# A change to a kernel

A Trainium2 kernel in raw Bass for eight cores. Each change is traced through the code before it is run; then its result is given, and at the end why.

## The inputs

From the reference program:

~~~python
D_MODEL = 2048
BATCH = 4
SEQ = 2048
DEPTH = 1
DEC_BATCH = 128
DEC_SEQ = 1
PAST_LEN = 16384
D_MIX = D_MODEL
D_GDN = D_MIX // 2
D_POOL = D_MIX - D_GDN
GDN_HEAD_DIM = 128
GDN_HEADS = D_GDN // GDN_HEAD_DIM
D_QKV = 3 * D_GDN
CONV_W = 4
CHUNK = 64
POOL_WINDOWS = (2, 4, 8, 16)
POOL_GROUPS = len(POOL_WINDOWS)
POOL_GROUP_DIM = D_POOL // POOL_GROUPS
POOL_BUF = max(POOL_WINDOWS) - 1
D_FF = 4 * D_MODEL
N_IN = D_QKV + D_GDN + 2 * GDN_HEADS + D_POOL
EPS = 1e-6
def setup_inputs(seed: int = 0) -> dict:
    key = jax.random.key(seed)
    ks = jax.random.split(key, 20)
    f32 = jnp.float32
    nrm = lambda k, shape, scale: jax.random.normal(k, shape, f32) * scale
    gain = lambda k, n: 1.0 + 0.05 * jax.random.normal(k, (DEPTH, n), f32)
    return {
        "x_prompt": nrm(ks[0], (BATCH, SEQ, D_MODEL), 1.0),
        "x_sample": nrm(ks[1], (DEC_BATCH, DEC_SEQ, D_MODEL), 1.0),
        "state_gdn": nrm(ks[2], (DEPTH, DEC_BATCH, GDN_HEADS, GDN_HEAD_DIM, GDN_HEAD_DIM), 0.1),
        "state_conv": nrm(ks[3], (DEPTH, DEC_BATCH, CONV_W - 1, D_QKV), 1.0),
        "state_pool": nrm(ks[4], (DEPTH, DEC_BATCH, POOL_BUF, D_POOL), 1.0),
        "norm_pre_mix": gain(ks[5], D_MODEL),
        "w_in": nrm(ks[6], (DEPTH, D_MODEL, N_IN), D_MODEL ** -0.5),
        "conv_w": nrm(ks[7], (DEPTH, CONV_W, D_QKV), CONV_W ** -0.5),
        "a_log": jnp.log(jax.random.uniform(ks[8], (DEPTH, GDN_HEADS), f32, 1.0, 16.0)),
        "dt_bias": nrm(ks[9], (DEPTH, GDN_HEADS), 0.1),
        "norm_gdn_out": gain(ks[10], GDN_HEAD_DIM),
        "w_pool": nrm(ks[11], (DEPTH, POOL_GROUPS, POOL_GROUP_DIM, POOL_GROUP_DIM), POOL_GROUP_DIM ** -0.5),
        "pool_scale": 1.0 + 0.1 * jax.random.normal(ks[12], (DEPTH, D_POOL), f32),
        "w_out": nrm(ks[13], (DEPTH, D_MIX, D_MODEL), D_MIX ** -0.5),
        "norm_post_mix": gain(ks[14], D_MODEL),
        "norm_pre_mlp": gain(ks[15], D_MODEL),
        "w_up": nrm(ks[16], (DEPTH, D_MODEL, D_FF), D_MODEL ** -0.5),
        "w_down": nrm(ks[17], (DEPTH, D_FF, D_MODEL), D_FF ** -0.5),
        "norm_post_mlp": gain(ks[18], D_MODEL),
    }
~~~

## The kernel

This version passes the check below. Parts that the changes do not touch are left out, as marked.

~~~python
from contextlib import ExitStack
import numpy as np
import concourse.bass as bass
import concourse.mybir as mybir
from concourse.bass_utils import run_bass_kernel_spmd
F32 = mybir.dt.float32
BF16 = mybir.dt.bfloat16
AF = mybir.ActivationFunctionType
ALU = mybir.AluOpType
D = 2048
NIN = 5136
TP = 1024
# ... lines 13 to 19 left out
UB = ((0, 347), (347, 347), (694, 346))
# ... lines 21 to 34 left out
KQVN = {"q": 0, "k": 1, "v": 2}
# ... lines 36 to 39 left out
DV_A = ["A"] + ["Z%d" % l for l in LEV] + ["kd"]
DV_B = ["A"] + ["Z%d" % l for l in LEV] + ["kd", "intra"]
# ... lines 42 to 67 left out
SV = ([x + str(h) + str(q) for h in H2 for x, q4 in (("x", 3), ("a", 5)) for q in range(q4)]
      + ["z%d%d%d" % (a, q, x) for a in H2 for q in H2 for x in H2]
      + ["m0", "m1", "sil", "sq", "nrm", "qs", "gd0", "gd1", "eb", "qk", "qkc", "kq0", "kq1", "ks", "dl0", "dl1", "dl2", "os0", "qk2", "os1", "osq",
         "rso", "os2", "os3", "mix", "dt0", "dt1"] + ["p%d%d" % (g, x) for g in range(4) for x in H2] + ["ke0", "ke1"])
SA = ["e0", "e1", "e2", "l0", "l1", "b0", "b1", "eg", "r0", "r1"] + ["pl%d" % k for k in range(8)]
SP = (["x%d%d" % (h, q) for h in H2 for q in range(3)] + ["z%d%d" % (a, q) for a in H2 for q in H2] + ["sq", "gd", "qk"]
      + ["S%d" % t for t in range(TS)] + ["os", "t0", "t1", "pl"])
sv_ = lambda name: SV.index(name) + 1
# ... lines 76 to 79 left out
class Plan:
    def __init__(self):
        self.items, self.units, self.banks = [], [], []
        self.last = {}
        self.rot = {}
        self.n = dict(cv=0, v=0, kk=0, raw=0, u=0, pp=0, tr=0)
        self.acc_user = {}
    def take(self, ph, sem, cnt):
        prev = self.last.get(ph)
        self.last[ph] = (sem, cnt)
        return prev
    def unit(self, kind, c0):
        self.units.append(dict(kind=kind, c0=c0, end=None))
        return len(self.units) - 1
    def wbank(self, u, low, high, sem, cnt, **kw):
        k = self.rot.get((low, high), 0)
        self.rot[(low, high)] = k + 1
        ph = low + k % (high - low)
        b = dict(idx=len(self.banks), unit=u, ph=ph, prev=self.take(ph, sem, cnt), **kw)
        self.banks.append(b)
        if u is not None:
            self.units[u]["end"] = b["idx"] + 1
        return b
    def proj(self, kind, h, part, bi, u, j):
        t0, n = BLK[bi]
        s = dict(kind=kind, h=h, part=part, bi=bi, t0=t0, n=n, unit=u, j=j, smp=16 if (part == 1 and bi == 2) else 0,
                 halo=0 if kind == "gate" else (16 if kind == "u" else 4), first=(h % 4 == 0 and bi == 0))
        c = self.n
        if kind in KQVN:
# ... lines 109 to 111 left out
            s["acc_free"] = self.acc_user.get(s["cv"] % 4)
# ... lines 113 to 119 left out
        elif kind == "gate":
# ... lines 121 to 127 left out
        if s["smp"] and kind != "gate":
            c["raw"] += 1
        s["bank"], s["done"] = len(self.banks), done
        self.banks.append(dict(idx=s["bank"], unit=u))
        self.units[u]["end"] = s["bank"] + 1
        return s
    def assign(self):
        k, odd = 0, 0
        for x in self.items:
            if x[0] == "nt":
                g = 2 * x[1] + x[2]
                if x[1] < 8:
                    x[3].append((3 + g % 4, ("x_hT", g - 3) if g >= 4 else None))
                else:
                    x[3].append((6, ("x_hT", g) if g > 16 else ("ab_dv", 6)))
            elif x[0] == "pq" and x[2] == 0:
# ... lines 144 to 150 left out
            elif x[0] == "pp":
                x[1]["prev"] = self.take(2, "pp_ac", x[1]["k"] + 1)
    def blocks(self, lst):
        out, todo = [], {}
        for b, spec in enumerate(lst + [None] * 5):
            if spec is not None:
                (kind, h, part, bi, u, j, new, done) = spec
                s = self.proj(kind, h, part, bi, u, j)
                s["new"] = new
                steps = {}
                if kind in KQVN:
                    steps = {"pc1": (1, 0), "pc2": (1, 1), "pc3": (1, 2), "ps0": (1, 3), "ps1": (2, 0), "ps2": (2, 1), "pm": (2, 2)}
                elif kind == "gate":
                    steps = {"ps0": (1, 0), "ps1": (1, 1), "ps2": (1, 2), "pm": (1, 2)}
                if kind == "k":
                    steps.update(pn0=(2, 3), pn1=(3, 1), pn2=(3, 2), pn3=(3, 3), pn4=(4, 0))
                for x, (db, q) in steps.items():
                    todo.setdefault((b + db, q), []).append((x, s))
            for qi in range(4):
                if spec is not None:
                    out.append(("pq", s, qi))
                out += todo.pop((b, qi), [])
            if spec is not None:
                if done:
                    out.append(("w", u))
                if kind == "u" and j == 1:
                    for dch in H2:
                        todo.setdefault((b + 1, 1 + 2 * dch), []).append(("pp", dict(g=h // 2, bi=bi, k=c2(self, "pp", 1), u=s["u"], dch=dch)))
                out.append(("slot", b))
        return out
    def units_of(self, kind, part, hs, c0, order="block"):
        us = [self.unit("w_in", c0 + h * 128) for h in hs[::2]]
        seq = [(ui, j, bi) for ui in range(len(us)) for j in H2 for bi in range(3)]
        if order == "block":
            seq = [(ui, j, bi) for bi in range(3) for ui in range(len(us)) for j in H2]
        if kind == "u":
            seq = [(ui, j, bi) for ui in range(len(us)) for bi in range(3) for j in H2]
        out = []
        for i, (ui, j, bi) in enumerate(seq):
            out.append((kind, hs[2 * ui + j], part, bi, us[ui], j, all(x[0] != ui for x in seq[:i]), all(x[0] != ui for x in seq[i + 1:])))
        return out
    def chunk(self, n):
        main = n >= 16
        lane = 3 + n % 2
        bank = lambda sem, cnt: (lane, self.take(lane, sem, cnt))
        gd, ga = "gd%d" % (n % 2), "ga%d" % (n % 2)
        n1 = [("gK", n) + bank(gd, V_(n, "A")), ("gI", n) + bank(ga, A_(n, "IL"))]
        n2 = []
        for l in LEV:
            (n1 if l < 3 else n2).append(("gW", n) + bank(ga, A_(n, "W%d" % l)) + (l,))
            (n1 if l < 3 else n2).append(("gZ", n) + bank(gd, V_(n, "Z%d" % l)) + (l,))
        n2 += [("gk", n), ("gD", n) + bank(gd, V_(n, "kd"))]
        if main:
            n2.append(("gQ", n) + bank(gd, V_(n, "intra")))
        if n + 2 < 32:
            n2.append(("gf", n + 2))
        return n1, n2
    def chain(self, n):
        main = n >= 16
        bank = lambda sem, cnt: (5, self.take(5, sem, cnt))
        c = [("gX", n) + bank("ca", CA_(n, "X")), ("gy", n) + bank("ca", CA_(n, "y")), ("gS", n) + bank("cd", CD_(n, "S"))]
        if main:
            c.append(("go", n, 6, self.take(6, "cd", CD_(n, "Fin"))))
        c.append(("gB", n))
        if main:
            c += [("gR", n) + bank("ca", CA_(n, "Ln")), ("gF", n)]
        return c
def c2(pl, k, n):
# ... lines 219 to 224 stand in the diff
    pos, acc = [0] * len(lists), [0.0] * len(lists)
    while any(pos[k] < len(l) for k, l in enumerate(lists)):
        k = min((k for k, l in enumerate(lists) if pos[k] < len(l)), key=lambda k: acc[k] / tot[k])
        x = lists[k][pos[k]]
        out.append(x)
# ... lines 230 to 247 stand in the diff
        out, b = [], 0
        for x in items:
            if lo <= b < hi:
                out.append(x)
            if x[0] == "slot":
                b += 1
        return out
    def pre(t, last):
        return ntile(t) + ([("x", t + 2), ("na", t + 2)] if t + 2 < last else [])
    second = {}
    W_Q, W_K, W_V, W_G, W_U = 0, 1024, 2048, 3072, 4112
    G0, G1 = [0, 1, 2, 3], [4, 5, 6, 7]
    it += [("x", 0), ("x", 1), ("na", 0), ("na", 1), ("w", None)]
    allb = pl.blocks(pl.units_of("k", 0, G0, W_K)
                     + pl.units_of("v", 0, G0, W_V) + pl.units_of("k", 0, G1, W_K) + pl.units_of("v", 0, G1, W_V)
                     + pl.units_of("k", 1, G0, W_K) + pl.units_of("v", 1, G0, W_V) + pl.units_of("q", 1, G0, W_Q)
                     + pl.units_of("gate", 1, G0, W_G) + pl.units_of("k", 1, G1, W_K) + pl.units_of("v", 1, G1, W_V) + pl.units_of("q", 1, G1, W_Q)
                     + pl.units_of("gate", 1, G1, W_G) + pl.units_of("u", 1, list(range(8)), W_U))
    for t in range(3):
        it += pre(t, 8)
    it += weave(slots(allb, 0, 4), pre(3, 8) + pre(4, 8) + pre(5, 8))
# ... lines 269 to 297 stand in the diff
    for ph in range(8):
        pl.last[ph] = None
    wo = [pl.unit("w_out", (x // 2, x % 2)) for x in range(3)]
    for p, n4 in [(p, n4) for n4 in range(4) for p in H2] + [(p, n4) for p in range(2, 9) for n4 in range(4)]:
        t = MID[p]
        b = pl.wbank(wo[min(2 * n4 + 1, 2)] if n4 < 2 else None, 2, 8, "o_ev", len(out) + 1)
        if n4 == 0:
            pl.units[wo[0]]["end"] = b["idx"] + 1
        out.append(dict(bank=b["idx"], n4=n4, t=t, p=p, i=len(out)))
        if t == 8 and n4 == 3:
            for q in range(4):
                comb.append(dict(bank=pl.wbank(None, 2, 8, "z_cb", len(comb) + 1)["idx"], q=q))
    def comb4(low):
        for q in range(4):
            comb.append(dict(bank=pl.wbank(None, low, 8, "z_cb", len(comb) + 1)["idx"], q=q))
    for G in range(8):
        us = [pl.unit("w_up", G * 1024 + k * 256) for k in range(4)]
        order = [(k, c0, n, j) for k in range(4) for j in H2 for c0, n in UB]
        if G == 0:
            order = [(k, c0, n, j) for c0, n in UB for k in H2 for j in H2] + order[12:]
        seen = set()
        for k, c0, n, j in order:
            b = pl.wbank(us[k], 2 if G == 0 and k < 2 and c0 < 694 else 0, 8, "f_re", len(up) + 1)
            up.append(dict(bank=b["idx"], i=len(up), unit=us[k], G=G, fc=k * 2 + j, j=j, c0=c0, n=n, new=k not in seen))
            seen.add(k)
        if G < 7:
            for n4 in range(4):
                w = pl.unit("w_down", (G, n4))
                for i in range(9):
                    b = pl.wbank(w, 0, 8, "f_dn", len(down) + 1)
                    down.append(dict(bank=b["idx"], i=len(down), unit=w, G=G, n4=n4, t=i, new=(i == 0)))
        else:
            for i in (8, 0, 1, 2, 3, 4, 5, 6, 7):
                for n4 in (2, 3, 0, 1):
                    b = pl.wbank(None, 0, 8, "f_dn", len(down) + 1)
                    down.append(dict(bank=b["idx"], i=len(down), unit=None, G=G, n4=n4, t=i, new=False))
                if i == 0:
                    comb4(0)
    return pl, out, up, down, comb
def build_program():
# ... lines 338 to 365 left out
    NV, NK, NCV, NPP, NUB = PL.n["v"], PL.n["kk"], PL.n["cv"], PL.n["pp"], PL.n["u"]
    with ExitStack() as st:
        sb = lambda n, s, d: st.enter_context(nc.sbuf_tensor(n, s, d))
        SEM = {}
        def sem(n):
            SEM[n] = st.enter_context(nc.semaphore(n))
            return SEM[n]
        pb = [st.enter_context(nc.psum_tensor("pb%d" % i, [128, 512], F32)) for i in range(8)]
# ... lines 374 to 420 left out
        for lane in H2:
            Ep.append(a1f(512))
            o = off[0]
            Em.append(a1f(512))
            IL.append(arena1b[:, 2 * o:2 * o + 512])
            Wb.append(arena1b[:, 2 * o + 512:2 * o + 1024])
            for lst in (Eb, DTB, DTBs, At, kg, qg, kd, intra):
                lst.append(a1b(512))
        Xb, yb, osq, qsq = (a1b(512) for _ in range(4))
        rsw, rg = a1f(512), a1f(512)
        acc = [a1f(400) for _ in range(4)]
# ... lines 432 to 434 left out
        assert off[0] <= 25152, off[0]
        uraw, uA, uB = [acc[0], acc[1]], rs, rk
        uw = [[acc[2 + k].bitcast(BF16)[:, x * 400:(x + 1) * 400] for x in H2] for k in H2]
# ... lines 438 to 457 left out
        assert o <= 6144, o
# ... lines 459 to 471 left out
        nrm = arena1[:, 18688:20736]
# ... lines 473 to 490 left out
        gp, ga, gd, gq, ge, fa, fo, gk = ([sem(x + "0"), sem(x + "1")] for x in ("gp", "ga", "gd", "gq", "ge", "fa", "fo", "gk"))
        cp, ca, cd, co, wp_d = sem("cp"), sem("ca"), sem("cd"), sem("co"), sem("wp_d")
        t_pe, t_dv, t_tl, t_out = sem("t_pe"), sem("t_dv"), sem("t_tl"), sem("t_out")
        s_p, s_v, s_a, dl_d = sem("s_p"), sem("s_v"), sem("s_a"), sem("dl_d")
# ... lines 495 to 512 left out
        V_END = sv_("ke1")
# ... lines 514 to 519 left out
        W_OUT0 = [i for i, u in enumerate(UNITS) if u["kind"] == "w_out"][0]
        def wo_tile(x):
            return wbuf[(W_OUT0 + x) % NW] if x < 3 else wox[x - 3]
        def w_tile(s):
            if s["unit"] is not None:
# ... lines 525 to 528 left out
        for it in ITEMS:
            if it[0] == "pq" and it[2] == 3:
                s = it[1]
                key = (s["kind"], s["part"], s["h"] // 4, s["bi"])
                if s["kind"] == "k":
                    DONE[key] = s["kk"] + 1
                elif "v" in s:
                    DONE[key] = s["v"] + 1
                else:
                    ud += 2 + s["h"] // 2 + (2 if s["bi"] == 0 else 0)
# ... lines 539 to 544 left out
        block = st.enter_context(nc.Block())
        @block.tensor
        def _(e):
            def free(prev):
                if prev is not None:
                    e.wait_ge(SEM[prev[0]], prev[1])
            def quarter(s, qi):
# ... lines 552 to 557 left out
                c0 = HC + s["t0"] - s["halo"]
                n = s["n"] + s["halo"] + s["smp"]
# ... lines 560 to 635 left out
            for it in ITEMS:
                k = it[0]
                if k == "pq":
                    quarter(it[1], it[2])
                elif k == "nt":
                    ntile(it[1], it[2], it[3][0])
                elif k == "pn1":
# ... lines 643 to 647 left out
                elif k == "ab1":
# ... lines 649 to 660 left out
                elif k == "ab2":
                    part = it[1]
                    e.wait_ge(ab_ac, 12 if part else 4)
                    e.wait_ge(ab_dv, 11 if part else 2)
                    e.matmul(out=pb[6][:, 0:64], lhsT=utri[:], rhs=gw[:], start=True, stop=True)
                    e.matmul(out=pb[6][:, 64:128], lhsT=onesf[:], rhs=gw[:], start=True, stop=True).then_inc(ab_mm, 1)
                elif k == "ab3":
                    part = it[1]
                    e.wait_ge(ab_dv, 14 if part else 5)
                    e.wait_ge(ab_ac, 14 if part else 6)
                    e.transpose(out=pb[6][0:64, 0:128], in_=gcs[:], identity=identf[:]).then_inc(ab_mm, 1)
                elif k == "pp":
                    s = it[1]
                    t0, n = BLK[s["bi"]]
                    e.wait_ge(u_dv, U_END[s["u"]])
                    e.wait_ge(u_dv, U_END[s["u"] - 1])
                    if s["k"] == 0:
                        e.wait_ge(wp_d, 16)
                    free(s["prev"])
                    for x in H2:
                        ins = e.matmul(out=pb[2][:, 0:n], lhsT=wpl[:, s["g"], x, s["dch"] * 128:(s["dch"] + 1) * 128],
                                       rhs=uw[(s["u"] // 2) % 2][x][:, 0:n], start=(x == 0), stop=(x == 1))
                    ins.then_inc(pp_mm, 1)
                elif k == "sx":
                    h, q = it[1], it[2]
                    e.wait_ge(st_d[h], 16)
                    e.wait_ge(ab_dv, 6)
                    i6 = 3 * h + q
                    if i6 >= 2:
                        e.wait_ge(s_v, sv_("x%d%d" % ((i6 - 2) // 3, (i6 - 2) % 3)))
                    for x in range(4):
                        ins = e.transpose(out=pb[6][:, (i6 % 2) * 256 + x * 48:(i6 % 2) * 256 + (x + 1) * 48], in_=stc[h][:, (q * 4 + x) * 128:(q * 4 + x + 1) * 128],
                                          identity=identf[0:48, 0:48])
                    ins.then_inc(s_p, 1)
                elif k == "sz":
                    a, q = it[1], it[2]
                    e.wait_ge(st_d[a], 32)
                    e.wait_ge(s_v, sv_("z%d%d1" % ((2 * a + q - 1) // 2, (2 * a + q - 1) % 2)) if a + q else sv_("x12"))
                    for x in range(4):
                        ins = e.transpose(out=pb[6][:, x * 120:(x + 1) * 120], in_=spc[a][:, (q * 4 + x) * 128:(q * 4 + x + 1) * 128],
                                          identity=identf[0:120, 0:120])
                    ins.then_inc(s_p, 1)
                elif k == "sF":
                    e.wait_ge(s_v, sv_("sq"))
                    free(bank7)
                    e.matmul(out=pb[7][:, 256:512], lhsT=onesb[:], rhs=sqs[:, :, :].rearrange("p c t -> p (c t)"), start=True, stop=True).then_inc(s_p, 1)
                elif k == "sH":
                    e.wait_ge(s_v, sv_("gd1"))
                    e.wait_ge(s_a, sa_("l0"))
                    e.matmul(out=pb[7][:, 256:512], lhsT=onesf[0:16, :], rhs=gd_[:, :, :, :].rearrange("t a h u -> t (a h u)"), start=True,
                             stop=True).then_inc(s_p, 1)
                elif k == "sJ":
                    e.wait_ge(s_v, sv_("qk"))
                    e.wait_ge(s_a, sa_("eg"))
                    e.matmul(out=pb[7][:, 256:384], lhsT=onesf[:], rhs=qk[:, :, :].rearrange("p h t -> p (h t)"), start=True, stop=True).then_inc(s_p, 1)
                elif k == "sS":
                    t = it[1]
                    e.wait_ge(s_v, sv_("kq1"))
# ... lines 719 to 722 left out
                elif k == "sL":
                    e.wait_ge(s_v, sv_("osq"))
                    e.matmul(out=pb[7][:, 256:384], lhsT=onesb[:], rhs=sqs[:, 0:8, :].rearrange("p h t -> p (h t)"), start=True, stop=True).then_inc(s_p, 1)
                elif k == "sO":
                    e.wait_ge(s_v, sv_("dt0") if it[1] else sv_("mix"))
# ... lines 728 to 730 left out
                elif k == "sP":
                    e.wait_ge(s_v, sv_("p31"))
# ... lines 733 to 737 left out
                elif k[0] == "g" and k not in ("gf", "gk", "gB", "gF"):
# ... lines 739 to 743 left out
                    if k == "gK":
# ... lines 745 to 748 left out
                    elif k == "gD":
                        free(prev)
                        heads(lambda h, s: e.transpose(out=pbh[ph][:, s], in_=KT[g][:, h, t0:t0 + 128], identity=identb[:])).then_inc(gp[l], 1)
                    elif k == "gI":
                        e.wait_ge(gd[l], V_(n, "A"))
# ... lines 754 to 758 left out
                    elif k == "gQ":
# ... lines 760 to 763 left out
                    elif k == "gW":
# ... lines 765 to 772 left out
                    elif k == "gZ":
# ... lines 774 to 776 left out
                    elif k == "gX":
                        e.wait_ge(gk[l], OG_(n, "kg"))
# ... lines 779 to 788 left out
                    elif k == "gy":
# ... lines 790 to 793 left out
                    elif k == "go":
                        e.wait_ge(ca, CA_(n, "y"))
                        e.wait_ge(gd[l], V_(n, "intra"))
                        e.wait_ge(gk[l], OG_(n, "qg"))
# ... lines 798 to 802 left out
                    elif k == "gS":
# ... lines 804 to 807 left out
                    elif k == "gR":
# ... lines 809 to 876 left out
        def _(e):
            def conv(s, jj):
                ps = pb[BANKS[s["bank"]]["ph"]]
                ch, a = KQVN[s["kind"]] * 8 + s["h"], acc[s["cv"] % 4][:, 0:s["n"]]
# ... lines 881 to 884 left out
                cw = pvec[:, PV_CONV + ch * 4 + jj:PV_CONV + ch * 4 + jj + 1]
                e.scalar_tensor_tensor(out=a, in0=ps[:, 1 + jj:1 + jj + s["n"]], scalar=cw, in1=a, op0=ALU.mult, op1=ALU.add).then_inc(p_tp, 1)
            def silu(s):
# ... lines 888 to 890 left out
                if s["kind"] == "gate":
                    n += s["smp"]
                    if s["first"] and s["h"] == 0:
# ... lines 894 to 897 left out
                a = acc[s["cv"] % 4][:, 0:n]
# ... lines 899 to 902 left out
                if s["first"] and s["part"]:
# ... lines 904 to 906 left out
            def knorm(s):
                kk, g = s["kk"], s["h"] // 4
                e.wait_ge(n_ln, 2 * kk + 2)
                if s["first"] and s["part"]:
                    for l in H2:
                        e.wait_ge(gp[l], P_(8 * g + 6 + l, "D"))
                e.tensor_tensor(out=KT[g][:, s["h"] % 4, s["t0"]:s["t0"] + s["n"]], in0=acc[s["cv"] % 4][:, 0:s["n"]], in1=rk[kk % 2][:, 0:s["n"]],
                                op=ALU.mult).then_inc(n_kh, 1)
            def pool_in(s):
# ... lines 916 to 920 left out
                while q < win:
# ... lines 922 to 933 left out
                if s["bi"] == 0:
# ... lines 935 to 943 left out
            def post(i, z, fv, xres):
# ... lines 945 to 947 left out
                e.scalar_tensor_tensor(out=fv[0:r, :], in0=fv[0:r, :], scalar=rs_, in1=nrm[0:r, :], op0=ALU.mult, op1=ALU.mult).then_inc(z_st, 1)
# ... lines 949 to 954 left out
            def merge(c, dst):
                e.wait_ge(mm, c["bank"] + 1)
                e.tensor_copy(out=dst[0:16, c["q"] * 512:(c["q"] + 1) * 512], in_=pb[BANKS[c["bank"]]["ph"]][0:16, 0:512]).then_inc(z_cb, 1)
# ... lines 958 to 969 left out
            for it in ITEMS:
                k = it[0]
                if k == "pq" and it[2] == 3:
# ... lines 973 to 976 left out
                elif k == "pm":
                    silu(it[1])
                elif k == "pn4":
                    knorm(it[1])
                elif k == "na":
# ... lines 982 to 985 left out
                elif k == "nt":
# ... lines 987 to 992 left out
                elif k == "hc":
# ... lines 994 to 996 left out
                elif k == "ab1":
# ... lines 998 to 1014 left out
                elif k == "ab2":
# ... lines 1016 to 1023 left out
                elif k == "ab3":
# ... lines 1025 to 1030 left out
                elif k == "sx":
                    h, q = it[1], it[2]
                    e.wait_ge(s_p, sp_("x%d%d" % (h, q)))
                    if h:
                        e.wait_ge(s_v, sv_("a04"))
                    c0 = ((3 * h + q) % 2) * 256
                    e.tensor_copy(out=stT[:, q * 4:q * 4 + 4, :], in_=pb[6][:, c0:c0 + 192].rearrange("p (k t) -> p k t", k=4)).then_inc(s_v, 1)
                elif k == "sy":
                    h = it[1]
                    stv = stT.rearrange("p c (t j) -> p c t j", j=3)
                    hc = slice(12 * h, 12 * h + 12)
                    e.wait_ge(s_v, sv_("x%d2" % h))
                    for jj in range(3):
                        cw = cwv[:, hc, jj:jj + 1].to_broadcast([128, 12, 16])
                        if jj == 0:
                            e.tensor_tensor(out=spre[:, hc, :], in0=stv[:, :, :, 0], in1=cw, op=ALU.mult).then_inc(s_v, 1)
                        else:
                            e.wait_ge(s_v, sv_("a%d%d" % (h, 2 * jj - 2)))
                            e.tensor_tensor(out=sttmp, in0=stv[:, :, :, jj], in1=cw, op=ALU.mult).then_inc(s_v, 1)
                            e.wait_ge(s_v, sv_("a%d%d" % (h, 2 * jj - 1)))
                            e.tensor_tensor(out=spre[:, hc, :], in0=spre[:, hc, :], in1=sttmp, op=ALU.add).then_inc(s_v, 1)
                elif k == "sz":
# ... lines 1053 to 1059 left out
                elif k == "sA":
                    e.wait_ge(cp, CP_(23, "S"))
                    e.tensor_tensor(out=smp, in0=rawtail[:, 0:24, 16:32], in1=cwv[:, :, 3:4].to_broadcast([128, 24, 16]), op=ALU.mult).then_inc(s_v, 1)
                    e.wait_ge(s_v, sv_("m0"))
                    e.tensor_tensor(out=smp, in0=smp, in1=spre[:], op=ALU.add).then_inc(s_v, 1)
                elif k == "sE":
                    e.wait_ge(s_a, sa_("e2"))
                    e.tensor_tensor(out=smp, in0=smp, in1=stmp, op=ALU.mult).then_inc(s_v, 1)
                    e.wait_ge(s_v, sv_("sil"))
                    e.tensor_tensor(out=sqs, in0=smp[:, 0:16, :], in1=smp[:, 0:16, :], op=ALU.mult).then_inc(s_v, 1)
                elif k == "sG":
                    e.wait_ge(s_a, sa_("l1"))
                    e.tensor_tensor(out=smp[:, 0:16, :], in0=smp[:, 0:16, :], in1=stmp[:, 0:16, :], op=ALU.mult).then_inc(s_v, 1)
                    e.wait_ge(s_v, sv_("nrm"))
                    e.tensor_scalar_mul(out=smp[:, 0:8, :], in0=smp[:, 0:8, :], scalar1=128.0 ** -0.5).then_inc(s_v, 1)
                elif k == "sH":
# ... lines 1076 to 1079 left out
                elif k == "sI":
                    e.wait_ge(s_a, sa_("eg"))
                    e.tensor_copy(out=egb[:, 1, :, :].rearrange("p h t -> p (h t)"), in_=pb[7][:, 384:512]).then_inc(s_v, 1)
                elif k == "sJ":
                    e.wait_ge(s_v, sv_("qs"))
                    e.tensor_tensor(out=qk, in0=smp[:, 0:8, :], in1=smp[:, 8:16, :], op=ALU.mult).then_inc(s_v, 1)
                elif k == "sK":
# ... lines 1087 to 1090 left out
                elif k == "sL":
# ... lines 1092 to 1094 left out
                    e.wait_ge(s_v, sv_("ks"))
                    e.tensor_tensor(out=dl, in0=ksq[:, :, :, 0], in1=egb[:, 0, :, :], op=ALU.mult).then_inc(s_v, 1)
                    e.wait_ge(s_v, sv_("dl0"))
                    e.tensor_tensor(out=dl, in0=smp[:, 16:24, :], in1=dl, op=ALU.subtract).then_inc(s_v, 1)
                    e.wait_ge(s_v, sv_("dl1"))
                    e.tensor_tensor(out=dl, in0=dl, in1=egb[:, 1, :, :], op=ALU.mult).then_inc(s_v, 1)
                    e.tensor_tensor(out=osT, in0=ksq[:, :, :, 1], in1=egb[:, 0, :, :], op=ALU.mult).then_inc(s_v, 1)
                    e.wait_ge(s_v, sv_("os0"))
                    e.tensor_tensor(out=qk, in0=qk, in1=dl, op=ALU.mult).then_inc(s_v, 1)
                    e.wait_ge(s_v, sv_("qk2"))
                    e.tensor_tensor(out=osT, in0=osT, in1=qk, op=ALU.add).then_inc(s_v, 1)
                    e.wait_ge(s_v, sv_("os1"))
                    e.tensor_tensor(out=sqs[:, 0:8, :], in0=osT, in1=osT, op=ALU.mult).then_inc(s_v, 1)
                elif k == "sM":
# ... lines 1109 to 1111 left out
                elif k == "sN":
                    e.wait_ge(s_a, sa_("r1"))
                    e.tensor_tensor(out=osT, in0=osT, in1=rso, op=ALU.mult).then_inc(s_v, 1)
                    e.wait_ge(s_v, sv_("os2"))
                    e.tensor_scalar_mul(out=osT, in0=osT, scalar1=pvec[:, PV_GDNOUT:PV_GDNOUT + 1]).then_inc(s_v, 1)
                    e.wait_ge(s_v, sv_("os3"))
                    e.wait_ge(p_mul, DONE["gate", 1, 1, 2])
                    e.tensor_tensor(out=mixT[:, 0:8, TP:NM], in0=osT, in1=mixT[:, 0:8, TP:NM], op=ALU.mult).then_inc(s_v, 1)
                elif k == "sO":
                    e.wait_ge(s_p, sp_("t%d" % it[1]))
                    e.tensor_copy(out=dtm[:, it[1] * 512:(it[1] + 1) * 512], in_=pb[7][0:16, :]).then_inc(s_v, 1)
                elif k == "sP":
                    e.wait_ge(p_raw, PL.n["raw"])
                    for g in range(4):
# ... lines 1126 to 1128 left out
                        e.wait_ge(s_v, sv_("p%d0" % g))
# ... lines 1130 to 1135 left out
                elif k[0] == "g" and k not in ("gf", "gk", "gB"):
                    n = it[1]
                    part, g, c, l = where(n)
                    main = part == 1
                    t0, w0 = c * 128, ws(n)
                    ps = h4(pb[it[2]][:, :]) if len(it) > 2 else None
                    if k == "gK":
                        e.wait_ge(gp[l], P_(n, "K"))
                        if main:
# ... lines 1145 to 1149 left out
                        e.tensor_tensor(out=h4(At[l]), in0=ps, in1=h4((DTBs if main else DTB)[l]), op=ALU.mult).then_inc(gd[l], 1)
                    elif k == "gD":
# ... lines 1152 to 1154 left out
                        e.wait_ge(ab_ac, 14 if main else 6)
                        e.tensor_tensor(out=h4(kd[l]), in0=h4(pbh[it[2]][:, 0:512]), in1=bch(kde[part][:, w0:w0 + 4]), op=ALU.mult).then_inc(gd[l], 1)
                    elif k == "gQ":
# ... lines 1158 to 1160 left out
                    elif k == "gZ":
# ... lines 1162 to 1165 left out
                    elif k == "gS":
# ... lines 1167 to 1175 left out
                    elif k == "gF":
# ... lines 1177 to 1216 left out
            for p in range(9):
                if MID[p] == 8:
                    for c in COMB[0:4]:
                        merge(c, ffr[p % 3])
# ... lines 1221 to 1248 left out
                        e.tensor_copy(out=dv, in_=pb[BANKS[s["bank"]]["ph"]][:, 0:512]).then_inc(f_dn, 1)
# ... lines 1250 to 1252 left out
                        e.tensor_tensor(out=dv, in0=dv, in1=pb[BANKS[s["bank"]]["ph"]][:, 0:512], op=ALU.add).then_inc(f_dn, 1)
# ... lines 1254 to 1263 left out
        def _(e):
            def tap0(s):
                ps = pb[BANKS[s["bank"]]["ph"]]
                ch = KQVN[s["kind"]] * 8 + s["h"]
                e.wait_ge(mm, s["bank"] + 1)
                if s["smp"]:
                    e.activation(out=rawtail[:, ch, :], in_=ps[:, 4 + 240:4 + 272], func=AF.Copy).then_inc(p_raw, 1)
                if s["acc_free"]:
                    e.wait_ge(SEM[s["acc_free"][0]], s["acc_free"][1])
                e.activation(out=acc[s["cv"] % 4][:, 0:s["n"]], in_=ps[:, 1:1 + s["n"]], func=AF.Copy,
                             scale=pvec[:, PV_CONV + ch * 4:PV_CONV + ch * 4 + 1]).then_inc(p_t0, 1)
# ... lines 1275 to 1293 left out
            def ksquare(s):
# ... lines 1295 to 1298 left out
                e.activation(out=sq[kk % 2][:, 0:n], in_=acc[s["cv"] % 4][:, 0:n], func=AF.Square).then_inc(n_sq, 1)
# ... lines 1300 to 1311 left out
            for it in ITEMS:
# ... lines 1313 to 1380 left out
                elif k == "gf":
# ... lines 1382 to 1384 left out
                    if n >= 2:
                        e.wait_ge(gk[l], OG_(n - 2, "qg", "kg"))
# ... lines 1387 to 1389 left out
                    if n >= 2:
                        e.wait_ge(gd[l], V_(n - 2, "intra", "A"))
# ... lines 1392 to 1395 left out
                elif k == "sB":
                    e.wait_ge(s_v, sv_("m1"))
# ... lines 1398 to 1418 left out
                elif k == "sM":
                    e.wait_ge(s_v, sv_("rso"))
# ... lines 1421 to 1423 left out
                elif k == "sP":
                    e.wait_ge(s_p, sp_("pl"))
# ... lines 1426 to 1464 left out
            def square_in(i, z, src, junk):
# ... lines 1466 to 1468 left out
                st = zst[0:r, z % 2:z % 2 + 1]
                if z:
                    e.wait_ge(z_ss, z)
                e.activation(out=junk[0:r, :], in_=src[0:r, :], func=AF.Square, accum_out=st).then_inc(z_rs, 1)
                e.wait_ge(z_rs, 2 * z + 1)
                e.activation(out=st, in_=st, func=AF.Ln, scale=1.0 / D, bias=epst[0:r, 0:1]).then_inc(z_rs, 1)
                e.wait_ge(z_rs, 2 * z + 2)
                e.activation(out=st, in_=st, func=AF.Exp, scale=-0.5).then_inc(z_ss, 1)
# ... lines 1477 to 1525 left out
        def _(e):
            def aff(t, pattern, cm, op, fill, k):
                e.wait_ge(c_pool, k)
                e.affine_select(out=t[:], in_=t[:], pattern=pattern, compare_op=op, fill=fill, base=0, channel_multiplier=cm).then_inc(c_pool, 1)
# ... lines 1530 to 1535 left out
            def w_load(i):
                u = UNITS[i]
                if i >= NW:
                    e.wait_ge(mm, UNITS[i - NW]["end"])
# ... lines 1540 to 1562 left out
            for it in ITEMS:
# ... lines 1564 to 1578 left out
                elif k == "wx":
                    e.wait_ge(mm, UNITS[N1 - 1]["end"])
                    for x in range(3, 7):
                        w_out_in(x // 2, x % 2, wox[x - 3], w_x[x - 3])
                elif k == "gf":
# ... lines 1584 to 1589 left out
                    if part:
                        e.wait_ge(fa[l], FA_(n, "DTB"))
                        if n >= 18:
                            e.wait_ge(gd[l], V_(n - 2, "A"))
                        e.tensor_tensor(out=h4(DTBs[l]), in0=h4(DTB[l]), in1=bc4(ustr[:]), op=ALU.mult).then_inc(fo[l], 1)
                elif k == "gk":
                    n = it[1]
                    part, g, c, l = where(n)
                    main, t0 = part == 1, c * 128
# ... lines 1599 to 1601 left out
                    e.tensor_tensor(out=h4(kg[l]), in0=KT[g][:, :, t0:t0 + 128], in1=h4(Eb[l]), op=ALU.mult).then_inc(gk[l], 1)
                    if main:
# ... lines 1604 to 1606 left out
                        e.tensor_tensor(out=h4(qg[l]), in0=QT[g][:, :, t0:t0 + 128], in1=h4(Eb[l]), op=ALU.mult).then_inc(gk[l], 1)
                elif k == "gK":
                    n = it[1]
                    part, g, c, l = where(n)
                    e.wait_ge(gd[l], V_(n, "A"))
# ... lines 1612 to 1614 left out
                elif k == "gR":
# ... lines 1616 to 1618 left out
                    e.wait_ge(p_mul, done("gate", n))
# ... lines 1620 to 1632 left out
            for n4 in H2:
                e.wait_ge(mm, UNITS[NU - NW + n4]["end"])
                w_down_in(7, n4, wbuf[(NU + n4) % NW], w_l[1 + n4])
        @block.sync
        def _(e):
            for it in ITEMS:
# ... lines 1639 to 1659 left out
                elif k == "sT":
                    t = it[1]
                    if t < 2:
                        for l in H2:
                            e.wait_ge(gp[l], P_(22 + l, "Q"))
                            e.wait_ge(gk[l], OG_(22 + l, "qg"))
# ... lines 1666 to 1668 left out
                elif k == "sO" and it[1] == 1:
                    e.wait_ge(s_v, sv_("dt1"))
# ... lines 1671 to 1688 left out
            e.dma_start(out=nrm, in_=nrm_post.ap()[0]).then_inc(z_n[0], 16)
# ... lines 1690 to 1709 left out
            e.dma_start(out=nrm, in_=nrm_post.ap()[1]).then_inc(z_n[1], 16)
# ... lines 1711 to 1745 left out
def _prep(inputs):
# ... lines 1747 to 1759 left out
    for c in range(8):
# ... lines 1761 to 1769 left out
        for g in range(4):
            pos = s * TP + np.arange(16)
            rows[RB_INVC + g * 16:RB_INVC + (g + 1) * 16] = 1.0 / np.minimum(pos + 1, 2 << g)
        m = dict(shared)
        m.update(xall=xall, rows_bc=np.broadcast_to(rows, (128, RB)).copy(),
                 st_gdn=f("state_gdn")[0, c * TS:(c + 1) * TS], st_conv=f("state_conv")[0, c * TS:(c + 1) * TS].reshape(TS * 3, 3072),
                 st_pool=f("state_pool")[0, c * TS:(c + 1) * TS].reshape(TS * 15, 1024))
# ... lines 1777 to 1779 left out
def kernel(**inputs):
# ... lines 1781 to 1788 left out
    pp = np.zeros((1, 4, 15, 1024), np.float32)
# ... lines 1790 to 1805 left out
~~~

## The check

Each version is built for the chip and then run in the instruction-level simulator with its race detector on. The run must end, and the outputs must be finite and agree with the reference within bounds. A version can fail by a data race, a semaphore race, a deadlock, NaN or inf, wrong values, a read of memory that it has not written, or a refusal by the build. The simulator fills memory that was never written with NaN and refuses most reads of bytes that still belong to an earlier tile.

## Change 1, to the kernel above

~~~diff
--- before.py
+++ after.py
@@ -219,6 +219,16 @@
     pl.n[k] += n
     return pl.n[k] - n
 COST = dict(pq=0.75, nt=1.25, sS=2.5, sF=0.5, sO=1.5, sx=0.5, sz=0.6, ab1=8.0, pn1=0.2, pp=0.8, gK=0.4, gD=0.4, gI=0.8, gQ=0.4, gW=0.4, gZ=0.4, gX=0.8, gy=0.4, gS=0.4, go=0.8, gR=0.5)
+STEP = dict(nt=(1.1, "V", 1.1), na=(0, "A", 2.5, "V", 1.1), hc=(0, "V", 0.3), ab1=(8.0, "V", 0.4, "A", 1.5), ab2=(0.5, "V", 0.8, "A", 0.5), ab3=(0.3, "V", 0.3),
+            pc1=(0, "V", 0.57), pc2=(0, "V", 0.57), pc3=(0, "V", 0.57), ps0=(0, "A", 0.5), ps1=(0, "A", 0.5), ps2=(0, "A", 0.5), pm=(0, "V", 0.65),
+            pn0=(0, "A", 0.5), pn1=(0.3,), pn2=(0, "A", 0.53), pn3=(0, "A", 0.5), pn4=(0, "V", 0.55), pp=(0.7, "A", 0.6),
+            gf=(0, "A", 0.6, "P", 1.25, "A", 1.6, "P", 1.25), gK=(0.9, "V", 0.7, "P", 1.2), gI=(1.8, "A", 0.6), gW=(0.9, "A", 0.6), gZ=(0.9, "V", 0.7),
+            gk=(0, "P", 2.4), gD=(0.5, "V", 0.7), gQ=(0.9, "V", 0.7), gX=(1.8, "A", 0.6), gy=(0.9, "A", 0.6), gS=(0.9, "V", 1.4), go=(1.8, "A", 1.2),
+            gB=(0, "A", 0.6), gR=(0.7, "A", 1.2, "P", 1.2), gF=(0, "V", 0.7), sx=(0.6, "V", 0.4), sy=(0, "V", 1.5), sz=(0.6, "V", 0.8), sS=(2.2,),
+            sA=(0, "V", 0.8), sB=(0, "A", 0.5), sC=(0, "A", 0.5), sD=(0, "A", 0.5), sE=(0, "V", 0.8), sF=(0.5, "A", 0.8), sG=(0, "A", 0.5, "V", 0.6),
+            sH=(0.5, "V", 0.6), sI=(0, "A", 0.3, "V", 0.3), sJ=(0.3, "V", 0.3), sK=(0, "V", 0.7), sL=(0.3, "V", 2.2), sM=(0, "V", 0.3, "A", 0.6),
+            sN=(0, "V", 0.8), sO=(0.8, "V", 0.6))
+HOP = 0.2
 def weave(*lists):
     out = []
     tot = [max(sum(COST.get(x[0], 0.0) for x in l), 0.1) for l in lists]
@@ -230,18 +240,165 @@
         pos[k] += 1
         acc[k] += COST.get(x[0], 0.0)
     return out
+class Order:
+    def __init__(self, last):
+        self.t = dict(T=0.0, A=0.0, V=0.0, P=0.0)
+        self.end = {}
+        self.last = last
+        self.users = []
+    def key(self, x):
+        k = x[0]
+        if k == "pq":
+            return ("pq", x[1]["bank"], x[2])
+        if k[0] == "p":
+            return (k, x[1]["k"] if k == "pp" else x[1]["bank"])
+        if k in ("gW", "gZ"):
+            return (k, x[1], x[4])
+        if k == "nt":
+            return (k, x[1], x[2])
+        return x[:2] if k[0] == "g" else tuple(x)
+    def needs(self, x):
+        k = x[0]
+        if k == "pq":
+            if x[2] == 0 and len(self.users) >= 3:
+                return [self.users[-3]]
+            return []
+        if k[0] == "p" and k != "pp":
+            s = x[1]
+            b = s["bank"]
+            gate = s["kind"] == "gate"
+            before = dict(pc1=("pq", b, 3), pc2=("pc1", b), pc3=("pc2", b), ps0=("pq", b, 3) if gate else ("pc3", b), ps1=("ps0", b), ps2=("ps1", b),
+                          pm=("ps2", b), pn0=("pm", b), pn1=("pn0", b), pn2=("pn1", b), pn3=("pn2", b), pn4=("pn3", b)) if k in STEP else {}
+            r = [before[k]] if k in before else []
+            if s["first"] and s["part"]:
+                g = s["h"] // 4
+                if k == "pm" and s["kind"] in ("v", "q"):
+                    r.append(("gB", 8 * g + 7))
+                if k == "pn4":
+                    r += [("gD", 8 * g + 6), ("gD", 8 * g + 7)]
+            return r
+        if k == "na":
+            return [("sz", 1, 1)] if x[1] >= 8 else []
+        if k == "nt":
+            return [("na", x[1])]
+        if k == "wp":
+            return [("gF", 23)]
+        if k == "sA":
+            return [("gF", 23), ("gf", 25)]
+        if k == "sx":
+            return [("s0",)] + ([("sx", (3 * x[1] + x[2] - 2) // 3, (3 * x[1] + x[2] - 2) % 3)] if 3 * x[1] + x[2] >= 2 else [])
+        if k == "sz":
+            return [("s1",)] if x[1] + x[2] == 0 else [("sz", (2 * x[1] + x[2] - 1) // 2, (2 * x[1] + x[2] - 1) % 2)]
+        if k == "sS":
+            return [("sT", x[1])]
+        if k[0] != "g":
+            return []
+        n = x[1]
+        p, g, bi = n // 16, (n // 8) % 2, (n % 8) // 3
+        blk = lambda kind, step: (step, self.last[kind, p, g, bi])
+        main = n >= 16
+        r = []
+        if k == "gf":
+            r = [("ab3", p)] + ([("gZ", n - 2, 5)] if n >= 2 else [])
+        elif k == "gK":
+            r = [blk("k", "pn4"), ("gf", n)] + ([("gQ" if n >= 18 else "gD", n - 2)] if n >= 2 else []) + ([("gB", n - 3)] if n >= 3 else [])
+            if n >= 19:
+                r.append(("gF", n - 3))
+        elif k == "gI":
+            r = [("gK", n)]
+        elif k == "gW":
+            r = [("gI", n)] if x[4] == 0 else [("gZ", n, x[4] - 1)]
+        elif k == "gZ":
+            r = [("gW", n, x[4])]
+        elif k == "gk":
+            r = [("gf", n)] + ([("gF" if n >= 18 else "gB", n - 2)] if n >= 2 else []) + ([blk("q", "pm")] if main else [])
+        elif k == "gD":
+            r = [("gF" if n >= 18 else "gB", n - 2)] if n >= 2 else []
+        elif k == "gQ":
+            r = [blk("q", "pm")]
+        elif k == "gX":
+            r = [("gk", n), blk("v", "pm")] + ([("gB", n - 1)] if n else []) + ([("gF", n - 1)] if n >= 17 else [])
+        elif k == "gy":
+            r = [("gX", n), ("gZ", n, 5)]
+        elif k == "gS":
+            r = [("gy", n), ("gD", n)]
+        elif k == "go":
+            r = [("gy", n), ("gQ", n)]
+        elif k == "gB":
+            r = [("gS", n)]
+        elif k == "gR":
+            r = [("go", n), blk("gate", "pm")]
+        elif k == "gF":
+            r = [("gR", n)]
+        return r
+    def ready(self, x):
+        r = self.needs(x)
+        if any(y not in self.end for y in r):
+            return None
+        st = self.steps(x)
+        t = max([self.end[y] + HOP for y in r], default=0.0)
+        if x[0] in ("s0", "s1", "sT", "x") or not (st[0] or len(st) > 1):
+            return 0.0
+        return max(0.0, t - self.t["T"]) if st[0] else max(0.0, t - max(self.t["T"], self.t[st[1]]))
+    def steps(self, x):
+        if x[0] != "pq":
+            return STEP.get(x[0], (0,))
+        s = x[1]
+        pe = 1.25 * (s["n"] + s["halo"]) / 388
+        if x[2] < 3 or s["kind"] == "gate":
+            return (pe,)
+        if s["kind"] == "u":
+            return (pe, "A", 0.55, "V", 0.67 * (2 + s["h"] // 2))
+        return (pe, "A", 0.54)
+    def put(self, x):
+        st = self.steps(x)
+        t = max([self.end[y] + HOP for y in self.needs(x)], default=0.0)
+        if st[0]:
+            t = self.t["T"] = max(self.t["T"], t) + st[0]
+        for eng, us in zip(st[1::2], st[2::2]):
+            t = self.t[eng] = max(self.t[eng], t + HOP) + us
+        self.end[self.key(x)] = t + {"x": 7.0, "s0": 20.0, "s1": 12.0, "sT": 6.0}.get(x[0], 0.0) + (self.t["T"] if x[0] in ("x", "s0", "s1", "sT") else 0.0)
+        if x[0] == "pq" and x[2] == 0:
+            s = x[1]
+            self.users.append({"gate": ("pm", s["bank"]), "u": ("pq", s["bank"], 3)}.get(s["kind"], ("pc3", s["bank"])))
+    def merge(self, lists, share):
+        out = []
+        tot = [max(sum(self.steps(x)[0] for x in l), 0.1) for l in lists]
+        pos, acc, base = [0] * len(lists), [0.0] * len(lists), [None] * len(lists)
+        for l in lists:
+            assert len(l)
+        while any(pos[k] < len(l) for k, l in enumerate(lists)):
+            left = [k for k, l in enumerate(lists) if pos[k] < len(l)]
+            wait = {k: self.ready(lists[k][pos[k]]) for k in left}
+            open_ = [k for k in left if wait[k] is not None]
+            assert open_, [lists[k][pos[k]][:2] for k in left]
+            far = lambda k: base[k] + (share[k] - base[k]) * acc[k] / tot[k]
+            for k in open_:
+                if base[k] is None:
+                    base[k] = max(0.0, min([far(y) for y in left if base[y] is not None], default=0.0)) if out else 0.0
+            k = min(open_, key=lambda k: (wait[k] if wait[k] > 0.15 else 0.0, far(k)))
+            x = lists[k][pos[k]]
+            self.put(x)
+            out.append(x)
+            pos[k] += 1
+            acc[k] += self.steps(x)[0]
+        return out
 def tables():
     pl = Plan()
     it = pl.items
     def ntile(t):
         return [("nt", t, half, []) for half in H2]
-    def gdn(p0):
-        out = []
+    def streams(p0):
+        lanes, ch = [[], []], []
         for n in range(8 * p0, 8 * p0 + (8 if p0 < 3 else 10)):
+            if n - 1 in second:
+                lanes[(n - 1) % 2] += second.pop(n - 1)
             if n < 32:
                 first, second[n] = pl.chunk(n)
-            out += weave(first if n < 32 else [], second.pop(n - 1, []), pl.chain(n - 2) if n >= 2 else [])
-        return out
+                lanes[n % 2] += first
+            if n >= 2:
+                ch += pl.chain(n - 2)
+        return lanes[0], lanes[1], ch
     def abs_(part):
         return [("ab1", part), ("ab2", part), ("ab3", part)]
     def slots(items, lo, hi):
@@ -269,29 +426,28 @@
     it += weave(slots(allb, 4, 8), pre(6, 8) + pre(7, 8))
     it += weave(slots(allb, 8, 13), abs_(0))
     it += [("gf", 0), ("gf", 1)]
+    last = {}
+    for x in allb:
+        if x[0] == "pq" and x[2] == 3:
+            last[x[1]["kind"], x[1]["part"], x[1]["h"] // 4, x[1]["bi"]] = x[1]["bank"]
+    order = Order(last)
+    for x in it:
+        order.put(x)
     early = [("s0",)] + [x for h in H2 for x in [("sx", h, q) for q in range(3)] + [("sy", h)]]
     early += [("s1",)] + [("sz", a, q) for a in H2 for q in H2]
-    it += weave(slots(allb, 13, 48) + [("x", 8), ("x", 9), ("na", 8), ("na", 9)], gdn(0), [("-",)] + early)
+    it += order.merge([slots(allb, 13, 48) + [("x", 8), ("x", 9), ("na", 8), ("na", 9)], early, *streams(0)], [1.0, 0.7, 1.0, 1.0, 1.0])
     nrm = [("hc",)] + pre(8, 17) + pre(9, 17) + pre(10, 17)
     nrm += weave(slots(allb, 48, 52), pre(11, 17) + pre(12, 17) + pre(13, 17))
     nrm += weave(slots(allb, 52, 56), pre(14, 17) + pre(15, 17) + pre(16, 17))
     nrm += weave(slots(allb, 56, 68), abs_(1)) + slots(allb, 68, 84)
-    it += weave(nrm, gdn(1))
-    it += weave(slots(allb, 84, 132), gdn(2))
+    it += order.merge([nrm, *streams(1)], [1.0] * 4)
+    it += order.merge([slots(allb, 84, 132), *streams(2)], [1.0] * 4)
     late = [("s" + x,) for x in "ABCDEFGHIJ"] + [("sT", 0), ("sT", 1), ("sK",)]
     for t in range(TS):
         late += [("sS", t)] + ([("sT", t + 2)] if t + 2 < TS else [])
     late += [("sL",), ("sM",), ("sN",), ("sO", 0), ("sO", 1)]
-    g3 = gdn(3)
-    cut3 = [x for x, i in enumerate(g3) if i == ("gB", 23)][0] + 1
-    w3 = slots(allb, 132, 144) + [("wp",)] + slots(allb, 144, 168) + [("wx",)] + slots(allb, 168, 999)
-    costs = [sum(COST.get(x[0], 0.0) for x in l) for l in (g3[:cut3], g3)]
-    acc, part = 0.0, 0
-    while acc < sum(COST.get(x[0], 0.0) for x in w3) * 1.15 * costs[0] / costs[1]:
-        acc += COST.get(w3[part][0], 0.0)
-        part += 1
-    it += weave(w3[:part], g3[:cut3])
-    it += weave(weave(w3[part:], late), g3[cut3:])
+    w3 = slots(allb, 132, 144) + [("wp",)] + slots(allb, 144, 999) + [("wx",)]
+    it += order.merge([w3, late, *streams(3)], [0.85, 1.0, 1.0, 1.0, 1.0])
     it += [("sP",), ("sQ",)]
     pl.assign()
     out, up, down, comb = [], [], [], []
~~~

### Trace

1. The hunks in order.
 - After `COST`: a table `STEP` of estimated engine times and `HOP = 0.2`. Host-side numbers only.
 - After `weave`: class `Order` (`key`, `needs`, `ready`, `steps`, `put`, `merge`). Host-side; it decides the order of `ITEMS`, which every engine walks.
 - `gdn(p0)` becomes `streams(p0)`: two lane lists and one chain list. PSUM lanes 3 and 4, bank 5, bank 6 for `go`; semaphores gp, ga, gd, gk, ca, cd, cp.
 - The woven phases become `order.merge([...])`; `early` loses its `("-",)`; `cut3` goes; `wp` stays behind slot 144; `wx` moves from slot 168 to the end of `w3`; `late` becomes a list of its own, gated through `needs`.
 - No engine instruction, operand, shape or buffer changes.

2. Per-lane order. Counts such as `V_(n, "A")` on `gd[l]` and `P_(n, "D")` on `gp[l]` assume a fixed order within a lane. First trips of `streams(0)`: n=0 puts n1(0) in lane 0; n=1 pops second(0) into lane 0 and puts n1(1) in lane 1; n=2 pops second(1) into lane 1 and puts n1(2) in lane 0. Lane 0 is n1(0), n2(0), n1(2), n2(2). At n=8, in `streams(1)`, second(7) goes to lane 1 before n1(9). At the end, n=32 pops second(31) into lane 1 and adds chain(30); n=33 adds chain(31). Nothing is lost or doubled.

3. Bank predecessors. Does `take` record a predecessor that the new order puts later? `chunk(n)` takes lane 3+n%2 in n1-then-n2 order, and chunks 0, 2, 4 follow one another in lane 0, as in step 2. `chain(n)` takes bank 5 in list order, and all chains sit in one list. `merge` advances one index per list and never swaps within one. The pq and pp banks are taken in `assign`, which reads the finished order. Closed.

4. Can `merge` itself fail? Keys: gW is `("gW", n, bank, prev, l)`, so `x[4]` is the level, and `needs` of gZ names `("gW", n, x[4])`. `("gZ", n, 5)` presumes that LEV is 0 to 5; its line is left out. For items already in `it`, `put` reads `self.end[y]` directly: nt needs na of the same t, which `pre` issues two tiles earlier; pc1 at (1,0) follows pq 3; ps0 of a k block at (1,3) follows pc3 at (1,2); pq needs pc3 three blocks back, placed at b+1. `gf` 0 needs ("ab3", 0), woven just before. No missing key.

5. Could every list be blocked, so that `assert open_` fires? First merge: na 8 waits for ("sz",1,1), whose list depends only on itself. Second: pn4 of block 48 needs gD 6, already put, and gD 7, in lane 1; gD 7 needs gB 5, put in the first merge. The first v pm needs gB 7; chain(7) needs second(7) and earlier chains. gf 16 needs ("ab3",1), in `nrm`. Third: pn4 of block 96 needs gD 14 and 15; gD 15 needs gB 13, the last chain of `streams(1)`. The gate pm that gR 16 needs lies in blocks 84 to 96, before that point or shortly after. Fourth: `wp` needs gF 23, which of the projection blocks needs only those of group 0. Each has an open head.

6. Run-time deadlock: an engine must not meet a wait whose producer stands later in its own stream.
 - `knorm` waits on `gp[l]` for `P_(8 * g + 6 + l, "D")`; `needs` of pn4 names both gD.
 - ACT at `gf` waits `gk[l]` for n-2 and `gd[l]` for `V_(n - 2, "intra", "A")`; gk, gD and gQ of n-2 precede `gf` n in the same lane list.
 - PE at `gX` waits `gk[l]` for kg: needs ("gk", n).
 - `go` waits for y, intra and qg: needs gy and gQ, while gk n precedes gQ n in its lane.
 - GpSimd at `gR` waits `p_mul`: needs the gate pm.
 - `sA` waits `CP_(23,"S")`: gF 23 follows gS 23.
 - `sT` waits Q and qg of 22 and 23: sT follows sA in `late`.

7. One wait has no entry in `needs`: `sN` has `e.wait_ge(p_mul, DONE["gate", 1, 1, 2])`, and `pm` runs on the same VectorE. Could sN precede the pm of block 143? That pm lies at block 144, quarter 2, just after `wp`. sN comes after the sixteen-or-so `sS` items at 2.2 µs each, near the end of `late`, whose share is 1.0; `w3` is steered to 0.85. A list with a smaller `far` and no wait wins, so `w3` has passed its first third (12 of 36 blocks) long before `late` nears 1.0. `wp` waits only for gF 23, which `sA` needs too. The margin is wide, though nothing enforces it.

8. `wx`: its GpSimd wait is `mm` of `UNITS[N1 - 1]["end"]`, the last w_in unit. It now stands after every pq of `w3`, so the wait can be met. The lines placing `wox` are left out; PE's count still follows all earlier PE items, and gF 23 stands before `wp`, hence before `wx`. A later place within `w3` cannot lose order against `w3`.

9. Bank 6 has several users, among them sx, sz, nt for t ≥ 8, ab, go. The first such nt frees only on `("ab_dv", 6)`, not on the VectorE reads of sz. `needs` puts na 8 after ("sz",1,1), and nt 8 after na 8. STEP gives na a VectorE part; its lines are left out, but nt waiting on na's VectorE result would order PE behind the sz read, since the Trainium skill (PSUM page) states that VectorE's queue is strict FIFO. `go` 16 comes a merge after all nt and ab items, and its inputs come from gf 16, which needs ab3 1. The skill's warning that engines colliding in one bank and quadrant raise an error is met on these paths as far as they are printed.

10. KT reuse: gk on GpSimd reads `KT[g]` and `knorm` waits only for gD, with no printed wait on gk. First part-1 blocks overwrite columns of the early chunks, whose gk was observed through gX and gS in the first merge. Columns of chunks 6 and 7 are written by the bi 2 blocks, from 56 on, with pn4 near block 60: roughly 40% through `nrm`. gS 7 is the second of eight chains, about 25%. With equal shares the chain is ahead by then, and gX 7 waits gk 7, so VectorE has followed it. Closed by margin rather than by a wait.

11. Sample semaphores s_p, s_v, s_a: `early` and `late` are each a single ordered list in separate merges, so SV, SA and SP counts hold. Bank 7 in `late` is guarded by `free(bank7)` at `sF`; the value's line is left out, and `late` overlapped gates and u blocks before as well.

12. Weighing. No certain failure emerged. Instructions and waits are intact, the lists preserve every counter's order, and printed cross-list waits have a matching `needs` entry except sN, where the shares keep a long distance. The riskiest access is the KT rewrite of step 10, closed by chain 7 running ahead of the bi 2 blocks. The remaining doubt is an overlay in left-out lines that relied on the former order. The forecast is a pass.

Verdict before the run: it passes the check (chance of passing: 69 in 100).

### Result

The version failed with a data race.

~~~text
PsumBankConflict: PSUM bank conflict (core 0): PE WRITE(pb6) and the earlier DVE READ(pb6) both use PSUM bank 6, partitions 0-31, and nothing orders them: the earlier instruction is DVE instruction #110 and engine PE is only synchronized with DVE instructions through #106.
Prior Instruction I-15433 : DVE TensorCopy out=[dt.float32@arena1_set+11264:[[25152, 128], [1, 192]]] in=[dt.float32@pb6_set:[[512, 128], [1, 192]]]  update:S[s_v]++1
Current Instruction I-711 :  PE Matmult out=[dt.float32@pb6_set+256:[[512, 128], [1, 48]]] in=[dt.float32@identf_set:[[128, 48], [1, 48]], dt.float32@arena1_set+8704:[[25152, 48], [1, 128]]] start_tensor_calc=True stop_tensor_calc=True is_transpose=True tile_size=(64, 128) tile_position=(0, 0) 
~~~

## Trying a fix

The message sets a PE transpose writing 48 columns of pb6 from column 256 against a DVE TensorCopy reading 192 columns from column 0. Both are `sx` items: `(i6 % 2) * 256` gives PE an odd `i6`, the copy an even one. The bases +8704 and +11264 make `i6` 1 against 0 likely. PE waits only for the copy of `i6 - 2`, and at `i6` 1 for none, so the halves are kept apart by columns, although they share bank 6. Replacing the `weave` with `order.merge([..., early, ...])` let consecutive `sx` items stand without the intervening waits that had likely covered the copy; `needs` of `sx` repeats the `i6 - 2` distance. A repair can make PE wait for the copy of `i6 - 1`, at every step after the first. The wait itself is the place, since a host-side order gives no synchronization. `sz` already waits for its direct predecessor, and its first item for `x12`.

~~~diff
--- before.py
+++ after.py
@@ -843,6 +843,6 @@
                     e.wait_ge(ab_dv, 6)
                     i6 = 3 * h + q
-                    if i6 >= 2:
-                        e.wait_ge(s_v, sv_("x%d%d" % ((i6 - 2) // 3, (i6 - 2) % 3)))
+                    if i6 >= 1:
+                        e.wait_ge(s_v, sv_("x%d%d" % ((i6 - 1) // 3, (i6 - 1) % 3)))
                     for x in range(4):
                         ins = e.transpose(out=pb[6][:, (i6 % 2) * 256 + x * 48:(i6 % 2) * 256 + (x + 1) * 48], in_=stc[h][:, (q * 4 + x) * 128:(q * 4 + x + 1) * 128],
~~~

Each `sx` transpose group now follows the preceding copy out of bank 6, so neither half is written while the other is read. The copy stands earlier in `ITEMS` and needs only the earlier PE group and, for h = 1, `a04` from the same VectorE stream, so no cycle arises. Counts and order of `ITEMS` stay. The remaining risk is another access that leaned on the old interleaving, such as the KT rewrite or an overlay in left-out lines. Chance of passing: 66 in 100.

The patched version passed the check.

The run confirms that waiting for the copy of `i6 - 1` removes the conflict and that the rest of the reordering passes the check. It does not show which waits ordered these accesses in the kernel before the change; the patched version was not run on a chip. The fault is cured. What goes is the overlap of one half's transposes with the other half's copy, which one bank never allowed. The `needs` entry for `sx` still names `i6 - 2` and could be mended to match.

## Why change 1 failed

The rule, on the Trainium skill's PSUM page, is that accesses by two engines must be ordered by bank and quadrant, not by address. The `sx` lines are older than the change: `weave` spread these cheap items thinly among gdn work, where PE likely met later VectorE counts, such as `gd[l]` waits. A chip would be harmed when the two overlap: the page measures TensorE writes against VectorE reads at disjoint columns as collisions.

The trace in hindsight. Step 9 went wrong. It lists `sx` among bank 6's users, then checks only nt and go against them, and ends that the collision warning "is met on these paths as far as they are printed". `sx` was never tested against the next `sx`. Running `i6` = 0, 1, 2 by hand shows no `s_v` wait at 1 and a wait for `x00` only at 2. `needs` repeats it: for h=0, q=1 it returns only `("s0",)`. The page the step cites says disjoint columns still collide.

Step 11 held that the ordered list settles the sample counts; true of counts, but it says nothing of PE running ahead of VectorE. Step 12's "No certain failure emerged" rests on both, and its "printed cross-list waits have a matching `needs` entry" asks only whether existing waits can be met, not whether one is missing. Step 12 also named the KT rewrite as the riskiest access and put the remaining doubt in left-out lines, while the fault lay in printed ones. The patched version does not touch the margins of steps 7 and 10, and its run reported nothing there.

To carry over. When a change reorders instructions around unchanged waits, take each PSUM tile used as alternating parts and check whether the parts share one 2 KiB bank in any 32-partition quadrant. If they do, and one engine writes a part while another reads the other, a wait for the copy two steps back is not enough, and spacing in the old order may have been the only protection.
